# A change to a kernel

A Trainium2 kernel in raw Bass. Each change is traced through the code before it is run; then its result is given, and at the end why.

## The inputs

From the reference program:

~~~python
D_MODEL = 1024
BATCH = 1
SEQ = 512
DEPTH = 2
GRID_W = 64
CTX_LEN = 256
N_MIXERS = 2
N_SSD_LAYERS = (DEPTH + N_MIXERS - 1) // N_MIXERS
N_ATTN_LAYERS = DEPTH // N_MIXERS
EPS = 1e-6
SSD_EXPAND = 2
D_INNER = SSD_EXPAND * D_MODEL
SSD_HEADDIM = 64
SSD_HEADS = D_INNER // SSD_HEADDIM
SSD_GROUPS = 8
SSD_HPG = SSD_HEADS // SSD_GROUPS
D_STATE = 128
CONV_W = 5
SSD_CHUNK = 128
CONV_DIM = D_INNER + 2 * SSD_GROUPS * D_STATE
SSD_IN_DIM = 2 * D_INNER + 2 * SSD_GROUPS * D_STATE + 2 * SSD_HEADS
HEAD_DIM = 64
N_Q_HEADS = D_MODEL // HEAD_DIM
N_KV_HEADS = 4
Q_PER_KV = N_Q_HEADS // N_KV_HEADS
D_ATTN = N_Q_HEADS * HEAD_DIM
QKV_DIM = (N_Q_HEADS + 2 * N_KV_HEADS) * HEAD_DIM
ROPE_AXIS_DIM = HEAD_DIM // 2
ROPE_THETA = 10000.0
Q_BLOCK = 128
N_EXPERTS = 16
D_EXPERT = D_MODEL
EC_CAPACITY = 2
DEPTH_2 = 1
CHUNK = 64
N_MEM = 256
BRANCH_WIDTH = 512
N_BRANCH = 3
LRU_WIDTH = BRANCH_WIDTH
LRU_BLOCKS = 8
LRU_BLOCK = LRU_WIDTH // LRU_BLOCKS
CONV_WIDTH = 4
LRU_C = 8.0
def setup_inputs(seed=0):
    out = dict(first_inputs(seed))
    for name, value in second_inputs(seed + 1).items():
        if name != "x":
            out[name + "_2"] = value
    return out
def setup_inputs(seed=0):
    import zlib
    import numpy as np
    out = dict(_drawn_inputs(seed))
    spreads = {}
    factors = {'attn_q_norm_w': 8.0,
     'attn_k_norm_w': 8.0,
     'lru_b_a_2': 22.642,
     'lru_b_x_2': 8.0,
     'pool_scale_2': 4.909,
     'b_gate_2': 8.0,
     'g_mix_post_2': 3.454,
     'g_mem_pre_2': 4.44,
     'g_mem_kv_2': 2.959,
     'g_mem_post_2': 13.894,
     'g_ffn_pre_2': 11.422,
     'g_ffn_post_2': 22.021}
    for name, (base, spread) in spreads.items():
        noise = np.random.default_rng([zlib.crc32(name.encode()), seed]).standard_normal(out[name].shape)
        drawn = base * np.exp(spread * noise) if base else spread * noise
        out[name] = __import__('jax').numpy.asarray(drawn.astype(out[name].dtype))
    for name, factor in factors.items():
        out[name] = (out[name] * factor).astype(out[name].dtype)
    return out
~~~

## The kernel

This version passes the check below. Parts that the changes do not touch are left out, as marked.

~~~python
from contextlib import ExitStack
import numpy as np
import concourse.bass as bass
from concourse import mybir
F32 = mybir.dt.float32
F32R = mybir.dt.float32r
BF16 = mybir.dt.bfloat16
ALU = mybir.AluOpType
ACT = mybir.ActivationFunctionType
AX = mybir.AxisListType
P = 128
D = 1024
KD = D // P
LAT, CTX = 512, 256
NL, NC = LAT // P, CTX // P
NT = NL + NC
TOK = LAT + CTX
EPS = 1e-6
HALF = 512
DI = 2048
H = 32
HD = 64
G = 8
HPG = H // G
# ... lines 25 to 29 left out
E = 16
NEG = -3.0e38
QH, KVH = 16, 4
# ... lines 33 to 35 left out
SLOTS = 3
# ... lines 37 to 39 left out
CUT = 2 * HALF
BLOCKS = SLOT // CUT
CUTS = 4
# ... lines 43 to 47 left out
def flat(ap):
    return ap.rearrange("p a b -> p (a b)")
# ... lines 50 to 58 left out
        self.ends = []
        self.hi, self.lo = env.hi, env.lo
# ... lines 61 to 66 left out
        first, before = len(self.ends), self.marks
# ... lines 68 to 72 left out
        before, blocks_before, out = self.marks, self.blocks_p, []
# ... lines 74 to 85 left out
        k, ks, cols, _ = blocks[m]
# ... lines 87 to 90 left out
        src, hi = views[k][:, ks, cols], self.part(self.hi, m, ks, cols)
# ... lines 92 to 95 left out
        k, ks, cols, _ = blocks[m]
        hi, lo = self.part(self.hi, m, ks, cols), self.part(self.lo, m, ks, cols)
# ... lines 98 to 116 left out
    def load_to(self, sp, end):
        while self.loaded < min(end, self.limit):
            k = self.loaded
            if k >= SLOTS:
                for sem, count in self.ends[k - SLOTS]:
                    sp.wait_ge(sem, count)
            src = self.plan[k]
            sp.dma_start(self.view(k, src.shape[1], src.shape[2]), src).then_inc(self.landed[k % SLOTS], 16)
            self.loaded += 1
# ... lines 126 to 143 left out
    def block(self, c, b):
        return self.slots[c][:, b * CUT:(b + 1) * CUT]
class Stage:
    def __init__(self, env, base):
        self.env = env
        self.at = base
    def __enter__(self):
        self.es = ExitStack()
        self.bank = self.env.sem_banks[self.env.stage % 2]
# ... lines 153 to 156 left out
    def sb(self, name, shape):
        size = int(np.prod(shape[1:]))
        self.at += size
        assert self.at <= AREA, (name, self.at)
        return carve(self.env, self.at - size, shape)
    def sbr(self, name, shape, dtype=F32R):
        self.at = -(-self.at // 8) * 8
        self.at += int(np.prod(shape[1:]))
        return carve_r(self.env, f"{name}_{self.env.stage}", self.at - int(np.prod(shape[1:])), shape, dtype)
    def sem(self, name):
        num = self.bank[self.n]
        self.n += 1
        return self.es.enter_context(self.env.nc.semaphore(f"{name}_{self.env.stage}", num))
    def block(self):
        b = self.es.enter_context(self.env.nc.Block())
        other = self.other
        @b.gpsimd
        def _(pool):
            pool.sem_clear(range(other[0], other[-1] + 1))
        return b
# ... lines 177 to 187 left out
def carve_r(env, name, at, shape, dtype=F32R):
# ... lines 189 to 208 left out
        tiles = -(-total // P)
        rows = st.sb("param_rows", [P, tiles, P])
        loaded, masks, turned = st.sem("rows_loaded"), st.sem("masks_made"), st.sem("rows_turned")
        copied = st.sem("columns_copied")
        pieces = []
        at = 0
# ... lines 215 to 223 left out
        block = st.block()
        ps = env.ps
        @block.sync
        def _(sp):
            sp.wait_ge(masks, 1)
            for src, t, r, k in pieces:
                sp.dma_start(rows[r:r + k, t, :], src).then_inc(loaded, 16)
            sp.dma_start(env.dtb[:], ins["ssd_dt_bias"].rearrange("a b c -> a (b c)")
                         .partition_broadcast(P)).then_inc(loaded, 16)
            env.ring_.load_to(sp, SLOTS)
            sp.wait_ge(loaded, 16 * (len(pieces) + 1))
# ... lines 235 to 260 left out
        def _(pe):
            pe.wait_ge(masks, 2)
            pe.wait_ge(loaded, 16 * (len(pieces) + 1))
            for t in range(tiles):
                pe.transpose(ps[:, t, 0:P], rows[:, t, :], env.ident[:]).then_inc(turned, 1)
        @block.vector
        def _(dve):
            for t in range(tiles):
                dve.wait_ge(turned, t + 1)
                dve.tensor_copy(env.cols[:, t * P:(t + 1) * P], ps[:, t, 0:P]).then_inc(copied, 1)
        @block.scalar
        def _(act):
            act.wait_ge(copied, 1)
            for v in range(2):
                act.activation(env.cond[:, :, v], env.cols[:, 8 * v:8 * v + 8], ACT.Silu)
def col(env, name, i=0):
# ... lines 277 to 279 left out
    ps, ring = env.ps, env.ring_
# ... lines 281 to 283 left out
        bias = st.sb("ada_bias", [2, 6 * D])
        bias_in, added, turned, stored = st.sem("bias_in"), st.sem("bias_added"), st.sem("mod_turned"), st.sem("mod_stored")
        first, m0 = ring.take([1] * n_chunks)
        block = st.block()
        @block.sync
        def _(sp):
            sp.dma_start(bias, env.ins["ada_b"][layer, :].partition_broadcast(2)).then_inc(bias_in, 16)
            ring.load_to(sp, first + n_chunks + SLOTS)
            sp.wait_ge(added, n_chunks)
            sp.dma_start(env.mod_dram[layer, :, :], mod).then_inc(stored, 16)
            sp.wait_ge(stored, 16)
# ... lines 295 to 331 left out
        mm = pe.matmul(out, a, b, start=start and n == 0, stop=stop and n == 2)
    return mm
def norm_turn(env, base, src, hT, groups, width=D, token_out=None, load=None, keep=None, ssd=False):
    parts = isinstance(hT, tuple)
    ps, ring = env.ps, env.ring_
# ... lines 337 to 347 left out
        xn = token_out if token_out is not None else st.sb("scaled", [P, nt, width])
        x_in, squared, eps_in, rooted = st.sem("x_in"), st.sem("squared"), st.sem("eps_in"), st.sem("rooted")
        scaled, turned = st.sem("rows_scaled"), st.sem("turned")
        out = [st.sem("even_features_out"), st.sem("odd_features_out")]
        t0 = groups[0][0]
        whole = st.sb("features", [P, 2, HALF]) if parts else None
        kept = st.sem("copy_kept")
        parted, inverse = st.sem("parts_made"), st.sem("rstd_ready")
# ... lines 356 to 358 left out
        block = st.block()
# ... lines 360 to 378 left out
        def _(pool):
            if ssd:
                pool.wait_ge(d_in, 16)
                for i in range(nt):
                    pool.wait_ge(xt_in[i % 2], 16 * (i // 2 + 1))
                    v = xb[:, i % 2, :].rearrange("p (h e) -> p h e", e=HD)
                    pool.tensor_tensor(v, v, dsk.unsqueeze(2).broadcast_to([P, H, HD]), ALU.mult).then_inc(dx, 1)
# ... lines 386 to 486 left out
    ps, ring, ins = env.ps, env.ring_, env.ins
# ... lines 488 to 502 left out
        conv, silu, turned, filed = st.sem("convolved"), st.sem("activated"), st.sem("turned"), st.sem("filed")
        tm_out = [st.sem("even_token_tiles_stored"), st.sem("odd_token_tiles_stored")]
        fm_out = [st.sem("even_features_stored"), st.sem("odd_features_stored")]
        two = [slice(2 * b, 2 * b + 2) for b in range(4)]
# ... lines 507 to 515 left out
        block = st.block()
# ... lines 517 to 562 left out
            def turn(f):
                pe.wait_ge(silu, f + 1)
                if f >= 2:
                    pe.wait_ge(filed, f - 1)
                b = 4 + 2 * (f % 2)
                src = sx[:, f % 2, :]
                for i in range(NT):
                    tr = pe.transpose(ps[:, b + i // 4, (i % 4) * P:(i % 4 + 1) * P], src[:, i * P:(i + 1) * P], env.ident[:])
                tr.then_inc(turned, 1)
# ... lines 572 to 587 left out
        def _(pool):
            ring.cut(pool, blocks, views)
# ... lines 590 to 664 left out
    ps = env.ps
# ... lines 666 to 681 left out
        sums, sums_e, sums_v = st.sem("sums"), st.sem("sums_exp"), st.sem("sums_neg")
# ... lines 683 to 686 left out
        block = st.block()
# ... lines 688 to 842 left out
def project_add(env, base, X, hT, kd, tiles, gate=None, norm=None, load=None):
    parts = isinstance(hT, tuple)
    ps, ring = env.ps, env.ring_
# ... lines 846 to 848 left out
        rows = gate[1] if gate else [norm]
# ... lines 850 to 853 left out
        rows_in, copied, eps_in, rooted, squared = (st.sem("rows_in"), st.sem("products_out"), st.sem("eps_in"),
                                                    st.sem("rooted"), st.sem("squared"))
# ... lines 856 to 868 left out
        block = st.block()
        @block.gpsimd
        def _(pool):
            if parts:
                ring.cut_rest(pool, cuts, views)
        @block.sync
        def _(sp):
            for j, r in enumerate(rows):
                sp.dma_start(spread[:, j, :], r.partition_broadcast(P)).then_inc(rows_in, 16)
            for i, s in load or ():
                sp.dma_start(X[:, i, :], s).then_inc(x_in, 16)
            ring.load_to(sp, len(ring.ends) + SLOTS)
# ... lines 881 to 951 left out
    ps = env.ps
    feed = env.feed
    segs = [(0, NL)] + ([(NL, NC)] if nt > NL else [])
    rows = 16 if nt == NL else 48
    rounds = PICK[0] // 8
    with Stage(env, X_END) as st:
        xn = st.sb("scaled", [P, nt, D])
# ... lines 959 to 964 left out
        shift = st.sb("logit_shift", [P, 2, E])
# ... lines 966 to 968 left out
        left = [st.sb(f"left_to_pick{i}", [rows, LAT]) for i in range(2)]
        val, at = st.sb("picked_values", [rows, PICK[0]]), st.sb("picked_at", [rows, PICK[0]])
# ... lines 971 to 973 left out
        inverse, scaled, stored = st.sem("rstd_ready"), st.sem("rows_scaled"), st.sem("rows_stored")
        turned, out_a, out_v = st.sem("turned"), st.sem("even_halves_out"), st.sem("odd_halves_out")
        router, shifted, logit = st.sem("router_ready"), st.sem("shift_summed"), st.sem("logits_done")
        centred, exped, cleared, aff_s = st.sem("centred"), st.sem("exp_done"), st.sem("affinities_cleared"), st.sem("aff_ready")
        by_expert, picked, by_slot = st.sem("aff_turned"), st.sem("picks_ready"), st.sem("picks_turned")
        block = st.block()
        @block.sync
        def _(sp):
            sp.dma_start(rw, env.ins["moe_router_w"][layer].rearrange("(k p) e -> p k e", p=P)).then_inc(w_in, 16)
            for c in range(CHUNKS):
                feed.load(sp, layer, 0, c)
            for i in range(nt):
                sp.wait_ge(scaled, i + 1)
                sp.dma_start(env.xn_dram[layer][i * P:(i + 1) * P, :], xn[:, i, :]).then_inc(stored, 16)
            sp.dma_start(env.sum_dram[layer][0:nt * P, :].rearrange("(t p) d -> p t d", p=P), X[:, 0:nt, :]).then_inc(stored, 16)
            sp.wait_ge(stored, 16 * (nt + 1))
        @block.gpsimd
        def _(pool):
            pool.memset(aff, -1.0).then_inc(cleared, 1)
        @block.tensor
        def _(pe):
            def turn(i):
                for h in range(2):
                    b = 2 * (i % 3) + h
                    if i >= 3:
                        pe.wait_ge((out_a, out_v)[h], i - 2)
                    for k in range(4):
                        a = (4 * h + k) * P
                        tr = pe.transpose(ps[:, b, k * P:(k + 1) * P], X[:, i, a:a + P], env.ident[:])
                    tr.then_inc(turned, 1)
# ... lines 1004 to 1110 left out
def experts(env, layer, X, nt):
    ps, ring, feed = env.ps, env.ring_, env.feed
    segs = [(0, PICK[0], 0)] + ([(PICK[0], PICK[1], 1)] if nt > NL else [])
    S = sum(s[1] for s in segs)
# ... lines 1115 to 1117 left out
    with Stage(env, 0) as st:
# ... lines 1119 to 1122 left out
        scale, shift = st.sb("slot_scales", [P, KD, S]), st.sb("slot_shifts", [P, KD, S])
# ... lines 1124 to 1130 left out
        turned, moded, xgh_s, xgl_s = (st.sem("gathered_turned"), st.sem("gathered_modulated"), st.sem("gathered_high"),
                                       st.sem("gathered_low"))
        high, low_v, low_p, used = st.sem("high_parts"), st.sem("low_by_dve"), st.sem("low_by_pool"), st.sem("parts_used")
# ... lines 1134 to 1136 left out
        block = st.block()
        part = lambda x, more, m: x[:, m % DEEP, :] if m % DEEP < CUTS else more[:, m % DEEP - CUTS, :]
        hi, lo = (lambda m: part(env.hi, hi2, m)), (lambda m: part(env.lo, lo2, m))
# ... lines 1140 to 1189 left out
        def _(pe):
# ... lines 1191 to 1219 left out
            def turn_gathered(e):
                pe.wait_ge(gathered[e % 2], g0 + 16 * (e // 2 + 1))
                for k in range(KD):
                    tr = pe.transpose(ps[:, 2 + k // 4, (k % 4) * S:(k % 4 + 1) * S], rows_in[e % 2][:, k * P:(k + 1) * P],
# ... lines 1224 to 1347 left out
def project(env, base, jobs):
    ps, ring = env.ps, env.ring_
    with Stage(env, base) as st:
        left = st.sem("sums_copied")
# ... lines 1352 to 1355 left out
        block = st.block()
        @block.sync
        def _(sp):
            ring.load_to(sp, len(ring.ends) + SLOTS)
        @block.gpsimd
        def _(pool):
            ring.cut_rest(pool, cuts, views)
        @block.tensor
        def _(pe):
            g = m = 0
            for kd, _, blocks in jobs:
                for ks, cols, groups in blocks:
                    pe.wait_ge(ring.low_p, b0 + m + 1)
                    hi, lo = (ring.part(x, m, ks, cols) for x in (ring.hi, ring.lo))
# ... lines 1370 to 1382 left out
        def _(act):
            g, marks = 0, m0
            m = ring.cut_after(act, cuts, views, 0, m0)
            for kd, _, blocks in jobs:
                for ks, _, groups in blocks:
# ... lines 1388 to 1391 left out
                    for _, rows, n, copies in groups:
                        marks += 1
                        act.wait_ge(ring.done, marks)
                        copies(act, ps[0:rows, g % 8, 0:n]).then_inc(left, 1)
                        g += 1
                    m = ring.cut_after(act, cuts, views, m, marks)
ALL_K = slice(0, KD)
# ... lines 1399 to 1409 left out
def turn(env, base, src, hT, nt, kd):
    ps = env.ps
    with Stage(env, base) as st:
        turned, left = st.sem("turned"), st.sem("copied")
        block = st.block()
        @block.tensor
        def _(pe):
            for k in range(kd):
                if k >= 8:
                    pe.wait_ge(left, k - 7)
                for t in range(nt):
                    tr = pe.transpose(ps[:, k % 8, t * P:(t + 1) * P], src[:, t, k * P:(k + 1) * P], env.ident[:])
                tr.then_inc(turned, 1)
        @block.vector
        def _(dve):
            for k in range(kd):
                dve.wait_ge(turned, k + 1)
                dve.tensor_copy(hT[:, k, :], ps[:, k % 8, 0:nt * P]).then_inc(left, 1)
        @block.sync
        def _(sp):
            env.ring_.load_to(sp, len(env.ring_.ends) + SLOTS)
def attend(env, base, steps, scale, width):
    ps = env.ps
    most = max(s[2] for s in steps)
    masked = any(s[3] is not None for s in steps)
    with Stage(env, base) as st:
        prob = st.sb("probabilities", [P, 2, most])
        pT = st.sb("probabilities_turned", [P, 2, most])
        sm = st.sb("masked_scores", [P, 2, most]) if masked else None
        stat = st.sb("row_stats", [P, 4, 4])
        score, shift, prob_s, turned = st.sem("scores"), st.sem("shift_ready"), st.sem("probabilities"), st.sem("turned")
        pT_a, pT_v, outs, left = (st.sem("turned_copied_by_act"), st.sem("turned_copied_by_dve"), st.sem("outputs"),
                                  st.sem("outputs_left"))
        block = st.block()
        @block.sync
        def _(sp):
            env.ring_.load_to(sp, len(env.ring_.ends) + SLOTS)
        @block.tensor
        def _(pe):
            def scores(n):
                q, k, keys = steps[n][:3]
                if n >= 2:
                    pe.wait_ge(prob_s, n - 1)
                    pe.wait_ge(shift, n - 1)
                for a in range(0, keys, HALF):
                    b = min(a + HALF, keys)
                    mm = pe.matmul(ps[:, 2 * (n % 2) + a // HALF, 0:b - a], q, k[:, a:b], start=True, stop=True)
                mm.then_inc(score, 1)
            def turn_probabilities(n):
                pe.wait_ge(prob_s, n + 1)
                if n >= 1:
                    pe.wait_ge(pT_a, n)
                    pe.wait_ge(pT_v, n)
                for t in range(steps[n][2] // P):
                    tr = pe.transpose(ps[:, 4 + t // 4, (t % 4) * P:(t % 4 + 1) * P], prob[:, n % 2, t * P:(t + 1) * P], env.ident[:])
                tr.then_inc(turned, 1)
            def output(n):
                keys, values = steps[n][2], steps[n][4]
                kt = keys // P
                if n >= 2:
                    pe.wait_ge(left, n - 1)
                pe.wait_ge(pT_a, n + 1)
                pe.wait_ge(pT_v, n + 1)
                for t in range(kt):
                    mm = pe.matmul(ps[:, 6 + n % 2, 0:width], pT[:, n % 2, t * P:(t + 1) * P], values[t], start=t == 0, stop=t == kt - 1)
                mm.then_inc(outs, 1)
# ... lines 1476 to 1483 left out
        def _(act):
            def copy_turned(n):
                act.wait_ge(turned, n + 1)
                w = min(steps[n][2], HALF)
                act.activation(pT[:, n % 2, 0:w], ps[:, 4, 0:w], ACT.Copy).then_inc(pT_a, 1)
            for n, (_, _, keys, mask, _, _) in enumerate(steps):
                act.wait_ge(shift, n + 1)
                if n >= 2:
                    act.wait_ge(turned, n - 1)
                if n >= 4:
                    act.wait_ge(left, n - 3)
                src = sm[:, n % 2, 0:keys] if mask is not None else ps[:, 2 * (n % 2):2 * (n % 2) + 2, :].rearrange("p a b -> p (a b)")[:, 0:keys]
                act.activation(prob[:, n % 2, 0:keys], src, ACT.Exp, scale=scale, bias=stat[:, n % 4, 1:2],
                               accum_out=stat[:, n % 4, 2:3])
# ... lines 1498 to 1502 left out
        def _(dve):
            def copy_turned(n):
                keys = steps[n][2]
                dve.wait_ge(turned, n + 1)
                if keys > HALF:
                    dve.tensor_copy(pT[:, n % 2, HALF:keys], ps[:, 5, 0:keys - HALF]).then_inc(pT_v, 1)
                else:
                    dve.drain().then_inc(pT_v, 1)
            def finish(n):
                dve.reciprocal(stat[:, n % 4, 3:4], stat[:, n % 4, 2:3])
                dve.drain()
                dve.wait_ge(outs, n + 1)
                dve.tensor_scalar(steps[n][5], ps[:, 6 + n % 2, 0:width], stat[:, n % 4, 3:4], None, ALU.mult).then_inc(left, 1)
            for n, (_, _, keys, mask, _, _) in enumerate(steps):
                dve.wait_ge(score, n + 1)
# ... lines 1518 to 1526 left out
                dve.tensor_scalar(stat[:, n % 4, 1:2], stat[:, n % 4, 0:1], -scale, None, ALU.mult).then_inc(shift, 1)
# ... lines 1528 to 1534 left out
def attend_heads(env, base, heads, keys, scale, width):
    ps = env.ps
    kt, n_steps = keys // P, NL * len(heads)
    with Stage(env, base) as st:
        prob = st.sb("probabilities", [P, 2, keys])
        pT = st.sb("probabilities_turned", [P, 2, kt * LAT])
        stat = st.sb("row_stats", [P, 4, 4])
        score, shift, exped, prob_s = st.sem("scores"), st.sem("shift_ready"), st.sem("exponentials"), st.sem("probabilities")
        turned, pT_a, pT_v = st.sem("turned"), st.sem("turned_copied_by_act"), st.sem("turned_copied_by_dve")
        outs, high, left = st.sem("outputs"), st.sem("outputs_high"), st.sem("outputs_left")
        block = st.block()
# ... lines 1546 to 1550 left out
        def _(sp):
            env.ring_.load_to(sp, len(env.ring_.ends) + SLOTS)
        @block.tensor
        def _(pe):
            def scores(n):
                q, k = heads[n // NL][:2]
                if n >= 2:
                    pe.wait_ge(exped, n - 1)
                    pe.wait_ge(shift, n - 1)
# ... lines 1560 to 1563 left out
                mm.then_inc(score, 1)
            def turn_probabilities(n):
                pe.wait_ge(prob_s, n + 1)
                if n >= 1:
                    pe.wait_ge(pT_a, n)
                    if kt > 4:
                        pe.wait_ge(pT_v, n)
                for t in range(kt):
                    tr = pe.transpose(ps[:, 4 + t // 4, (t % 4) * P:(t % 4 + 1) * P], prob[:, n % 2, t * P:(t + 1) * P], env.ident[:])
                tr.then_inc(turned, 1)
            def output(h):
                if h >= 2:
                    pe.wait_ge(left, h - 1)
                pe.wait_ge(pT_a, NL * (h + 1))
                if kt > 4:
                    pe.wait_ge(pT_v, NL * (h + 1))
# ... lines 1580 to 1582 left out
                mm.then_inc(outs, 1)
# ... lines 1584 to 1593 left out
        def _(act):
            def copy_turned(n):
                act.wait_ge(turned, n + 1)
                act.activation(turned_place(n, 0, first_kt),
                               ps[:, 4, 0:first_kt * P].rearrange("p (k q) -> p k q", k=first_kt), ACT.Copy).then_inc(pT_a, 1)
            def leave(h):
                act.wait_ge(outs, h + 1)
                act.activation(heads[h][3][0], ps[0:width, 6 + h % 2, :], ACT.Copy).then_inc(high, 1)
            for n in range(n_steps):
                act.wait_ge(shift, n + 1)
                if n >= 2:
                    act.wait_ge(turned, n - 1)
                src = ps[:, 2 * (n % 2):2 * (n % 2) + 2, :].rearrange("p a b -> p (a b)")[:, 0:keys]
                act.activation(prob[:, n % 2, :], src, ACT.Exp, scale=scale, bias=stat[:, n % 4, 1:2], accum_out=stat[:, n % 4, 2:3])
                act.drain().then_inc(exped, 1)
                if n >= 1:
                    copy_turned(n - 1)
                if n >= NL + 2 and (n - 1) % NL == 1:
                    leave((n - 1) // NL - 1)
            copy_turned(n_steps - 1)
            leave(len(heads) - 1)
        @block.vector
        def _(dve):
            def normalise(n):
                dve.wait_ge(exped, n + 1)
                dve.reciprocal(stat[:, n % 4, 3:4], stat[:, n % 4, 2:3])
                dve.drain()
                dve.tensor_scalar(prob[:, n % 2, :], prob[:, n % 2, :], stat[:, n % 4, 3:4], None, ALU.mult).then_inc(prob_s, 1)
            def copy_turned(n):
                if kt > 4:
                    dve.wait_ge(turned, n + 1)
                    dve.tensor_copy(turned_place(n, 4, kt),
                                    ps[:, 5, 0:(kt - 4) * P].rearrange("p (k q) -> p k q", k=kt - 4)).then_inc(pT_v, 1)
            def leave(h):
                dve.wait_ge(high, h + 1)
                hi, lo = heads[h][3]
                dve.tensor_tensor(lo, ps[0:width, 6 + h % 2, :], hi, ALU.subtract).then_inc(left, 1)
            def maximum(n):
                dve.wait_ge(score, n + 1)
                s = ps[:, 2 * (n % 2):2 * (n % 2) + 2, :].rearrange("p a b -> p (a b)")[:, 0:keys]
                dve.tensor_reduce(stat[:, n % 4, 0:1], s, AX.X, ALU.max)
                dve.drain()
                dve.tensor_scalar(stat[:, n % 4, 1:2], stat[:, n % 4, 0:1], -scale, None, ALU.mult).then_inc(shift, 1)
            maximum(0)
            for n in range(n_steps):
                normalise(n)
                if n + 1 < n_steps:
                    maximum(n + 1)
                copy_turned(n)
# ... lines 1643 to 1648 stand in the diff
    with Stage(env, base) as st:
        sq = st.sb("squares", [P, NL * D])
        sq2 = st.sb("products", [P, NL * D])
        kk = st.sb("keys_twice", [P, NT, KVH * P])
        ss = st.sb("head_rms", [P, n_q + n_k])
        wq, wk = st.sb("q_weight", [P, HD]), st.sb("k_weight", [P, HD])
        cos, sin = st.sb("cos", [P, NL, HD // 2]), st.sb("sin", [P, NL, HD // 2])
        w_in, eps_in, rooted, ready = st.sem("weights_in"), st.sem("eps_in"), st.sem("rooted"), st.sem("heads_ready")
        turned, left = st.sem("turned"), st.sem("copied")
        block = st.block()
        k = kv[:, :, 0:KVH * HD]
        heads = lambda x: x.rearrange("p t (h e) -> p t h e", e=HD)
        @block.sync
        def _(sp):
            sp.dma_start(wq, ins["attn_q_norm_w"][0].partition_broadcast(P)).then_inc(w_in, 16)
            sp.dma_start(wk, ins["attn_k_norm_w"][0].partition_broadcast(P)).then_inc(w_in, 16)
            sp.dma_start(cos, ins["rope_cos"].rearrange("(t p) c -> p t c", p=P)).then_inc(w_in, 16)
            sp.dma_start(sin, ins["rope_sin"].rearrange("(t p) c -> p t c", p=P)).then_inc(w_in, 16)
            env.ring_.load_to(sp, len(env.ring_.ends) + SLOTS)
        @block.scalar
        def _(act):
            act.wait_ge(eps_in, 1)
            act.activation(ss, ss, ACT.Sqrt).then_inc(rooted, 1)
        @block.vector
        def _(dve):
            dve.wait_ge(w_in, 64)
            flat_q = flat(q)
            dve.tensor_tensor(sq, flat_q, flat_q, ALU.mult)
            s2 = sq2[:, 0:NT * KVH * HD].rearrange("p (t c) -> p t c", t=NT)
            dve.tensor_tensor(s2, k, k, ALU.mult)
            dve.drain()
            dve.tensor_reduce(ss[:, 0:n_q], sq.rearrange("p (n e) -> p n e", e=HD), AX.X, ALU.add)
            dve.tensor_reduce(ss[:, n_q:], sq2[:, 0:NT * KVH * HD].rearrange("p (n e) -> p n e", e=HD), AX.X, ALU.add)
            dve.drain()
            dve.tensor_scalar(ss, ss, 1.0 / HD, EPS, ALU.mult, ALU.add).then_inc(eps_in, 1)
# ... lines 1684 to 1695 left out
            for x, nh in ((q, QH), (k, KVH)):
                for t in range(NL):
                    shape = [P, nh, half]
                    xt = x[:, t, :].rearrange("p (h e) -> p h e", e=HD)
                    lo, hi = xt[:, :, 0:half], xt[:, :, half:HD]
# ... lines 1701 to 1716 left out
            for j in range(QH // 2):
                dve.wait_ge(turned, n + 1)
                dve.tensor_copy(qT[:, j, :], ps[:, 2 * (n % 4), :]).then_inc(left, 1)
                n += 1
            for g in range(KVH):
                dve.wait_ge(turned, n + 1)
                b = 2 * (n % 4)
                dve.tensor_copy(kT[:, g, :], ps[:, b:b + 2, :].rearrange("p a b -> p (a b)")[:, 0:TOK]).then_inc(left, 1)
                n += 1
        @block.tensor
        def _(pe):
            pe.wait_ge(ready, 1)
            n = 0
            for src, nt, m in ((q, NL, QH // 2), (kk, NT, KVH)):
                for j in range(m):
                    if n >= 4:
                        pe.wait_ge(left, n - 3)
                    for t in range(nt):
                        tr = pe.transpose(ps[:, 2 * (n % 4) + t // 4, (t % 4) * P:(t % 4 + 1) * P], src[:, t, j * P:(j + 1) * P],
                                          env.ident[:])
                    tr.then_inc(turned, 1)
                    n += 1
def norm_rows(env, base, X, nt, weight):
    with Stage(env, base) as st:
        junk = st.sb("squares", [P, D])
        ss = st.sb("mean_square", [P, nt])
        row = st.sb("weight_rows", [P, D])
        w_in, squared, eps_in, rooted = st.sem("weight_in"), st.sem("squared"), st.sem("eps_in"), st.sem("rooted")
        block = st.block()
        @block.sync
        def _(sp):
            sp.dma_start(row, weight.partition_broadcast(P)).then_inc(w_in, 16)
        @block.scalar
        def _(act):
            for t in range(nt):
                act.drain()
                act.activation(junk, X[:, t, :], ACT.Square, scale=float(D) ** -0.5, accum_out=ss[:, t:t + 1]).then_inc(squared, 1)
            act.wait_ge(eps_in, 1)
            act.activation(ss, ss, ACT.Sqrt).then_inc(rooted, 1)
        @block.vector
        def _(dve):
            dve.wait_ge(squared, nt)
            dve.tensor_scalar(ss, ss, EPS, None, ALU.add).then_inc(eps_in, 1)
            dve.wait_ge(rooted, 1)
            dve.reciprocal(ss, ss)
            dve.drain()
            dve.wait_ge(w_in, 16)
            for t in range(nt):
                dve.scalar_tensor_tensor(X[:, t, :], X[:, t, :], ss[:, t:t + 1], row, ALU.mult, ALU.mult)
PAD3, PAD15 = TAPS2 - 1, 15
def recurrence(env, base, lx, gate, yT):
    ps, ins = env.ps, env.ins
    with Stage(env, base) as st:
# ... lines 1770 to 1777 left out
        sums, sig, th, done = st.sem("gate_sums"), st.sem("sigmoids"), st.sem("tanh_sqrt"), st.sem("tile_done")
        block = st.block()
        @block.sync
        def _(sp):
            sp.wait_ge(zeroed, 1)
            for m, name in enumerate(("lru_w_a_2", "lru_w_x_2")):
                for b in range(2):
                    src = ins[name][0].rearrange("(c b) i j -> b i c j", b=2)[b]
                    dst = wg[b * 64:(b + 1) * 64, m, :].rearrange("p (c j) -> p c j", c=4)[:, :, b * 64:(b + 1) * 64]
                    sp.dma_start(dst, src).then_inc(w_in, 16)
            env.ring_.load_to(sp, len(env.ring_.ends) + SLOTS)
        @block.tensor
        def _(pe):
            pe.wait_ge(w_in, 64)
            for c in range(4):
                pe.wait_ge(conv, c + 1)
                if c >= 2:
                    pe.wait_ge(sig, c - 1)
                for m in range(2):
                    mm = pe.matmul(ps[:, 2 * (c % 2) + m, :], wg[:, m, c * P:(c + 1) * P], ua[:, c, :], start=True, stop=True)
                mm.then_inc(sums, 1)
        @block.scalar
        def _(act):
            act.wait_ge(neg, 1)
            act.activation(sp_[1], sp_[1], ACT.Exp).then_inc(ex, 1)
# ... lines 1803 to 1856 left out
def index_masks(env, base, qi, ki, wi, mask, pl, yT):
    ps = env.ps
    heads, chunk, top_k = 8, 64, 128
    with Stage(env, base) as st:
        r = st.sb("relu", [P, 2, LAT])
        both = st.sb("scores_and_left_to_pick", [P, 2, 2, LAT])
        sc, work = both[:, 0], both[:, 1]
        both = both.rearrange("p a b c -> p (a b c)")
        sums_v = [both[:, n * (PAD15 + LAT):(n + 1) * (PAD15 + LAT)] for n in range(2)]
        top = st.sb("top8", [P, 8])
        w8 = st.sb("weights", [P, NL, heads])
        wp = st.sb("w_pool", [P, 4, P])
        sums = [st.sb(f"window_sum{i}", [P, PAD15 + LAT]) for i in range(2)]
# ... lines 1870 to 1874 left out
        block = st.block()
        order = [(t, h) for t in range(NL) for h in range(heads)]
        @block.sync
        def _(sp):
            sp.dma_start(wp, env.ins["w_pool_2"][0].rearrange("g c d -> c g d")).then_inc(w_in, 16)
            env.ring_.load_to(sp, len(env.ring_.ends) + SLOTS)
# ... lines 1881 to 1907 left out
        def _(pool):
            pool.wait_ge(counted, 1)
            for g in (0, 1):
                window(pool, g, sums).then_inc(ready, 1)
        @block.scalar
        def _(act):
            for n, (t, h) in enumerate(order):
                act.wait_ge(logit, n + 1)
                if n >= 2:
                    act.wait_ge(used, n - 1)
                act.activation(r[:, n % 2, 0:(t + 1) * P], ps[:, n % 4, 0:(t + 1) * P], ACT.Relu, scale=64 ** -0.5).then_inc(relu, 1)
            for g in range(4):
                act.wait_ge(mixed, g + 1)
                act.activation(yT[:, g, :], ps[:, 4 + g, :], ACT.Copy, scale=col(env, "pool_scale_2", g))
        @block.vector
        def _(dve):
# ... lines 1924 to 1931 left out
            for t in range(NL):
                keys = (t + 1) * P
                s = sc[:, t % 2, 0:keys]
                dve.drain()
                for h in range(heads):
# ... lines 1937 to 1939 left out
                    else:
                        dve.scalar_tensor_tensor(s, r[:, n % 2, 0:keys], w8[:, t, h:h + 1], s, ALU.mult, ALU.add).then_inc(used, 1)
# ... lines 1942 to 1959 left out
def merge(env, base, h, branches, acc, merged):
    ps, ring = env.ps, env.ring_
    with Stage(env, base) as st:
# ... lines 1963 to 1968 left out
        block = st.block()
        @block.sync
        def _(sp):
            ring.load_to(sp, len(ring.ends) + SLOTS)
        @block.tensor
        def _(pe):
            for c in range(6):
                dg, n = c // 3, c % 3
                for f in range(4):
# ... lines 1978 to 1981 left out
                    hi, lo = (ring.part(x, m, ALL_K, tile(f)) for x in (ring.hi, ring.lo))
# ... lines 1983 to 1994 left out
        def _(pool):
            ring.cut_rest(pool, cuts, views)
        @block.scalar
        def _(act):
            n_ = ring.cut_after(act, cuts, views, 0, m0)
            for c in range(6):
                dg, n = c // 3, c % 3
                for f in range(4):
                    act.wait_ge(ring.done, m0 + 8 * c + f + 1)
                    if c >= 1:
                        act.wait_ge(used, 4 * (c - 1) + f + 1)
                    act.activation(gs[:, f, :], ps[:, f, :], ACT.Sigmoid, bias=col(env, "b_gate_2", n * KD + dg * 4 + f)).then_inc(sig, 1)
                    n_ = ring.cut_after(act, cuts, views, n_, m0 + 8 * c + f + 1)
        @block.vector
        def _(dve):
            for c in range(6):
                dg, n = c // 3, c % 3
                for f in range(4):
# ... lines 2013 to 2022 left out
                    if n == 2:
                        hi, lo = (x[:, dg * 4 + f, :] for x in merged)
# ... lines 2025 to 2028 left out
def ffn_hidden(env, base, h, a):
    ps, ring = env.ps, env.ring_
    tiles = FF // P
    sizes = [min(4, tiles - 4 * c) for c in range(-(-tiles // 4))]
    with Stage(env, base) as st:
        sg = st.sb("silu_gate", [P, 4, LAT])
        whole = st.sbr("hidden", [P, 2, LAT], F32)
# ... lines 2036 to 2038 left out
        block = st.block()
        @block.sync
        def _(sp):
            ring.load_to(sp, len(ring.ends) + SLOTS)
        @block.tensor
        def _(pe):
            for c, m in enumerate(sizes):
                for part in range(2):
                    for f in range(m):
# ... lines 2048 to 2051 left out
                        hi, lo = (ring.part(x, n, ALL_K, tile(f)) for x in (ring.hi, ring.lo))
# ... lines 2053 to 2057 left out
        def _(pool):
            ring.cut_rest(pool, cuts, views)
# ... lines 2060 to 2072 left out
        def _(dve):
            for c, m in enumerate(sizes):
                for f in range(m):
                    dve.wait_ge(ring.done, m0 + 8 * c + m + f + 1)
                    dve.wait_ge(act_s, 4 * c + f + 1)
                    w, hi, lo = whole[:, f % 2, :], a[0][:, 4 * c + f, :], a[1][:, 4 * c + f, :]
# ... lines 2079 to 2083 left out
def store(env, X, out):
    with Stage(env, X_END) as st:
        stored = st.sem("stored")
        block = st.block()
        @block.sync
        def _(sp):
            sp.dma_start(out[0].rearrange("(t p) d -> p t d", p=P), X[:, 0:NL, :]).then_inc(stored, 16)
            sp.wait_ge(stored, 16)
def build(nc, ins, out):
    env = Env()
    env.nc, env.ins, env.out, env.stage, env.col_at = nc, ins, out, 0, {}
    def dram(name, shape):
        return nc.dram_tensor(name, shape, F32).ap()
    env.mod_dram = dram("mod_rows_dram", (2, 2, 6 * D))
    env.rows_dram = dram("rows_dram", (NL, P, D))
    env.xn_dram = [dram(f"normed_rows{i}", (n, D)) for i, n in enumerate((TOK, LAT))]
    env.sum_dram = [dram(f"summed_rows{i}", (n, D)) for i, n in enumerate((TOK, LAT))]
    env.z_dram = dram("z_dram", (NT, P, DI))
    env.x_dram = dram("x_dram", (NT, P, DI))
    env.b_dram = dram("b_dram", (NT, P, G * NS))
    env.bt_dram = dram("bt_dram", (P, G, TOK))
    env.ct_dram = dram("ct_dram", (P, G, TOK))
    def kview(w, cols):
        return w[:, cols].rearrange("(k p) n -> p k n", p=P)
    with ExitStack() as es:
        sb = lambda name, shape: es.enter_context(nc.sbuf_tensor(name, shape, F32))
# ... lines 2110 to 2112 left out
        env.hi = es.enter_context(nc.sbuf_tensor("weights_high", [P, CUTS, CUT], F32R))
        env.lo = es.enter_context(nc.sbuf_tensor("weights_low", [P, CUTS, CUT], F32R))
# ... lines 2115 to 2124 left out
        env.landed = [es.enter_context(nc.semaphore(f"slot{i}_landed")) for i in range(SLOTS)]
# ... lines 2126 to 2129 left out
        env.added = es.enter_context(nc.semaphore("expert_rows_added"))
# ... lines 2131 to 2172 left out
        X = carve(env, 0, [P, NT, D])
# ... lines 2174 to 2179 left out
        t.hh, t.hl = (carve_r(env, "h_parts", base + n * KD * TOK, [P, KD, TOK]) for n in range(2))
        xin = [(i, ins["x"][0, i * P:(i + 1) * P, :]) for i in range(NL)]
        xin += [(NL + i, ins["ctx"][0, i * P:(i + 1) * P, :]) for i in range(NC)]
        b1 = base + 2 * KD * TOK
# ... lines 2184 to 2186 left out
        t.y = carve(env, base, [P, NT, DI])
        ssd_scan(env, t, base + NT * DI)
        t.yT = carve(env, base + NT * DI, [P, 2 * KD, TOK])
        nw = lambda k: col(env, "ssd_norm_w", k)
        norm_turn(env, base + 2 * NT * DI, t.y, t.yT, [(0, NL, nw, None), (NL, NC, nw, None)], width=DI, token_out=t.y, ssd=True)
        md = env.mod_dram
        project_add(env, base + 2 * NT * DI, X, t.yT, 2 * KD, list(range(NT)),
                    gate=(lambda i: int(i >= NL), [md[0, 0, 2 * D:3 * D], md[0, 1, 2 * D:3 * D]]), load=xin)
        moe(env, 0, X, NT)
        modulation(env, 1)
        q, kv = carve(env, X_END, [P, NL, D]), carve(env, X_END + NL * D, [P, NT, HALF])
        at = X_END + NL * D + NT * HALF
        hp = tuple(carve_r(env, "h_parts", at + n * KD * TOK, [P, KD, TOK]) for n in range(2))
        norm_turn(env, at + 2 * KD * TOK, X, hp, [(0, NL, mc(1, 0), mc(0, 0)), (NL, NC, mc(1, 1), mc(0, 1))])
        half = slice(0, HALF)
        jobs = [(KD, HALF, tokens(hp, half, [(t_, copy_to(q[:, t_, n * HALF:(n + 1) * HALF])) for t_ in range(NL)]))
                for n in range(2)]
        jobs.append((KD, HALF, tokens(hp, half, [(t_, copy_to(kv[:, t_, :])) for t_ in range(NT)])))
        project(env, at + 2 * KD * TOK, jobs)
        qT, kT = carve(env, at, [P, QH // 2, LAT]), carve(env, at + QH // 2 * LAT, [P, KVH, TOK])
# ... lines 2207 to 2218 stand in the diff
        NLD = NL * D
        hp = tuple(carve_r(env, "h_parts", (1 + n) * NLD, [P, KD, LAT]) for n in range(2))
        norm_turn(env, 3 * NLD, X, hp, [(0, NL, lambda k: col(env, "g_mix_pre_2", k), None)])
        spent = at = 3 * NLD
        part, place = {}, {}
        for name, shape in (("lx", [P, 4, PAD3 + LAT]), ("gate", [P, 4, LAT]), ("pool", [P, 4, PAD15 + LAT]), ("q", [P, 4, LAT]),
                            ("qi", [P, 4, LAT]), ("k", [P, LAT]), ("ki", [P, LAT]), ("v", [P, NL, HD]), ("wi", [P, NL, 8]),
                            ("ya", [P, 4, LAT]), ("yb", [P, 4, LAT]), ("yc", [P, 4, LAT])):
            part[name], place[name] = carve(env, at, shape), at
            at += int(np.prod(shape[1:]))
        all_ = slice(0, LAT)
        def wide(name, pad, func=ACT.Copy):
            def copies(f):
                dst = part[name][:, f, pad:pad + LAT]
                def go(act, s):
                    if pad:
                        act.activation(part[name][:, f, 0:pad], s[:, 0:pad], ACT.Copy, scale=0.0)
                    return act.activation(dst, s, func)
                return go
            return (KD, HALF, [features(hp, tile(f), all_, copies(f)) for f in range(4)])
        def twice(dst):
            def copies(act, s):
                act.activation(dst[0:HD, :], s, ACT.Copy)
                return act.activation(dst[HD:P, :], s, ACT.Copy)
            return features(hp, slice(0, HD), all_, copies)
        jobs = [wide("lx", PAD3), wide("gate", 0, ACT.Gelu_apprx_tanh), wide("pool", PAD15), wide("q", 0)]
        jobs.append((KD, 2 * HD, [twice(part["k"])]
                     + tokens(hp, slice(HD, 2 * HD), [(t_, copy_to(part["v"][:, t_, :])) for t_ in range(NL)])))
        jobs.append(wide("qi", 0))
        jobs.append((KD, HD + 8, [twice(part["ki"])]
                     + tokens(hp, slice(HD, HD + 8), [(t_, copy_to(part["wi"][:, t_, :])) for t_ in range(NL)])))
# ... lines 2250 to 2255 left out
        for t_ in range(NL):
            for h in range(8):
                b, keys = slice((h % 2) * HD, (h % 2 + 1) * HD), (t_ + 1) * P
# ... lines 2259 to 2265 left out
        NM = 2
# ... lines 2267 to 2272 left out
        qT, kT, v = carve(env, at, [P, 4, LAT]), carve(env, at + 4 * LAT, [P, 4, NM * P]), carve(env, at + 6 * LAT, [P, NM, LAT])
        oT = tuple(carve_r(env, "outputs_parts", at + (8 + 4 * n) * LAT, [P, 4, LAT]) for n in range(2))
# ... lines 2275 to 2279 left out
        heads = [(qT[:, h, :], kT[:, h, :], [v[:, m, h * P:(h + 1) * P] for m in range(NM)], tuple(x[:, h, :] for x in oT)) for h in range(4)]
# ... lines 2281 to 2317 left out
~~~

## The check

Each version is built for the chip and then run in the instruction-level simulator with its race detector on. The run must end, and the outputs must be finite and agree with the reference within bounds. A version can fail by a data race, a semaphore race, a deadlock, NaN or inf, wrong values, a read of memory that it has not written, or a refusal by the build. The simulator fills memory that was never written with NaN and refuses most reads of bytes that still belong to an earlier tile.

## Change 1, to the kernel above

~~~diff
--- before.py
+++ after.py
@@ -1643,6 +1643,147 @@
                 if n >= NL and n % NL == 2:
                     leave(n // NL - 1)
             leave(len(heads) - 1)
+def attend_pairs(env, base, pairs, keys, scale):
+    ps = env.ps
+    kt = keys // P
+    n_units = NL * len(pairs)
+    with Stage(env, base) as st:
+        prob = st.sb("probabilities", [P, 2, 2 * keys])
+        pT = st.sb("probabilities_turned", [P, 2, 2 * keys])
+        whole = st.sb("outputs", [P, 2, 2 * P])
+        stat = st.sb("row_stats", [P, 4, 4])
+        score, shift, exped = st.sem("scores"), st.sem("shifts_ready"), st.sem("exponentials")
+        inverse, turned = st.sem("inverses_ready"), st.sem("banks_turned")
+        pT_a, pT_v = st.sem("turned_copied_by_act"), st.sem("turned_copied_by_dve")
+        outs, scaled, high, left = st.sem("outputs"), st.sem("outputs_scaled"), st.sem("outputs_high"), st.sem("outputs_left")
+        block = st.block()
+        def spot(n, a, b):
+            return flat(ps[:, 3 * (n % 2):3 * (n % 2) + 3, :])[:, a:b]
+        head = lambda r: slice(r * keys, (r + 1) * keys)
+        one = lambda n, r, i: stat[:, 2 * (n % 2) + r, i:i + 1]
+        by_act = lambda n: 1 + n % 2
+        def copied(n):
+            acts = sum(by_act(m) for m in range(n + 1))
+            return (pT_a, acts), (pT_v, 3 * (n + 1) - acts)
+        @block.sync
+        def _(sp):
+            env.ring_.load_to(sp, len(env.ring_.ends) + SLOTS)
+        @block.tensor
+        def _(pe):
+            def scores(n):
+                qs, ks = pairs[n // NL][0:2]
+                i = slice(n % NL * P, (n % NL + 1) * P)
+                if n >= 2:
+                    for sem, count in copied(n - 2):
+                        pe.wait_ge(sem, count)
+                for r, a, b in ((0, 0, HALF), (1, 2 * keys - HALF, 2 * keys), (0, HALF, keys), (1, keys, 2 * keys - HALF)):
+                    mm = pe.matmul(spot(n, a, b), qs[r][:, i], ks[r][:, a - r * keys:b - r * keys], start=True, stop=True,
+                                   skip_group_check=True)
+                mm.then_inc(score, 1)
+            def turn(n):
+                for t in range(2 * kt):
+                    if t == 0:
+                        pe.wait_ge(exped, 2 * n + 1)
+                    if t == 4:
+                        pe.wait_ge(exped, 2 * n + 2)
+                    tr = pe.transpose(spot(n, t * P, (t + 1) * P), prob[:, n % 2, t * P:(t + 1) * P], env.ident[:])
+                    if t % 4 == 3:
+                        tr.then_inc(turned, 1)
+            def output(n):
+                vs, m = pairs[n // NL][2], n // 2
+                if n % 2 == 0 and m >= 2:
+                    pe.wait_ge(scaled, m - 1)
+                for sem, count in copied(n):
+                    pe.wait_ge(sem, count)
+                a = n % 2 * P
+                rows = [slice(r * HD, (r + 1) * HD) for r in range(2)]
+                for t in range(kt):
+                    for r in range(2):
+                        b = r * keys + t * P
+                        pe.matmul(ps[rows[r], 6 + m % 2, a:a + P], vs[t], pT[:, n % 2, b:b + P], start=t == 0, stop=t == kt - 1,
+                                  skip_group_check=True)
+                pe.wait_ge(inverse, n + 1)
+                for r in range(2):
+                    mm = pe.matmul(ps[rows[r], 6 + m % 2, 2 * P + a:3 * P + a], one(n, r, 3).broadcast_to([P, HD]), env.ident[:],
+                                   start=True, stop=True, skip_group_check=True)
+                if n % 2 == 1:
+                    mm.then_inc(outs, 1)
+            scores(0)
+            for n in range(n_units):
+                if n + 1 < n_units:
+                    scores(n + 1)
+                turn(n)
+                if n >= 1:
+                    output(n - 1)
+            output(n_units - 1)
+        @block.scalar
+        def _(act):
+            def exponentials(n):
+                act.wait_ge(shift, n + 1)
+                if n >= 2:
+                    act.wait_ge(turned, 3 * (n - 1))
+                for r in range(2):
+                    act.activation(prob[:, n % 2, head(r)], spot(n, r * keys, (r + 1) * keys), ACT.Exp, scale=scale,
+                                   bias=one(n, r, 1), accum_out=one(n, r, 2)).then_inc(exped, 1)
+            def copy_turned(n):
+                for b in range(by_act(n)):
+                    s = slice(b * HALF, (b + 1) * HALF)
+                    act.wait_ge(turned, 3 * n + b + 1)
+                    act.activation(pT[:, n % 2, s], spot(n, s.start, s.stop), ACT.Copy).then_inc(pT_a, 1)
+            def leave(m):
+                act.wait_ge(scaled, m + 1)
+                p, a = m // 2, m % 2 * 2 * P
+                act.activation(pairs[p][3][0][:, a:a + 2 * P], whole[:, m % 2, :], ACT.Copy).then_inc(high, 1)
+            exponentials(0)
+            for n in range(n_units):
+                copy_turned(n)
+                if n + 1 < n_units:
+                    exponentials(n + 1)
+                if n % 2 == 0 and n >= 2:
+                    leave(n // 2 - 1)
+            leave(n_units // 2 - 1)
+        @block.vector
+        def _(dve):
+            def maxima(n):
+                dve.wait_ge(score, n + 1)
+                dve.tensor_reduce(stat[:, 2 * (n % 2):2 * (n % 2) + 2, 0], spot(n, 0, 2 * keys).rearrange("p (r k) -> p r k", r=2),
+                                  AX.X, ALU.max)
+                dve.drain()
+                dve.tensor_scalar(stat[:, 2 * (n % 2):2 * (n % 2) + 2, 1], stat[:, 2 * (n % 2):2 * (n % 2) + 2, 0], -scale, None,
+                                  ALU.mult).then_inc(shift, 1)
+            def invert(n):
+                dve.wait_ge(exped, 2 * n + 2)
+                dve.reciprocal(stat[:, 2 * (n % 2):2 * (n % 2) + 2, 3], stat[:, 2 * (n % 2):2 * (n % 2) + 2, 2]).then_inc(inverse, 1)
+            def copy_turned(n):
+                for b in range(by_act(n), 3):
+                    s = slice(b * HALF, (b + 1) * HALF)
+                    dve.wait_ge(turned, 3 * n + b + 1)
+                    dve.tensor_copy(pT[:, n % 2, s], spot(n, s.start, s.stop)).then_inc(pT_v, 1)
+            def scale_out(m):
+                dve.wait_ge(outs, m + 1)
+                if m >= 2:
+                    dve.wait_ge(high, m - 1)
+                b = ps[:, 6 + m % 2, :]
+                dve.tensor_copy(whole[:, m % 2, :], b[:, 2 * P:4 * P])
+                dve.drain()
+                dve.tensor_tensor(whole[:, m % 2, :], b[:, 0:2 * P], whole[:, m % 2, :], ALU.mult).then_inc(scaled, 1)
+            def leave(m):
+                dve.wait_ge(high, m + 1)
+                p, a = m // 2, m % 2 * 2 * P
+                hi, lo = (x[:, a:a + 2 * P] for x in pairs[p][3])
+                dve.tensor_tensor(lo, whole[:, m % 2, :], hi, ALU.subtract).then_inc(left, 1)
+            maxima(0)
+            for n in range(n_units):
+                if n + 1 < n_units:
+                    maxima(n + 1)
+                invert(n)
+                copy_turned(n)
+                if n % 2 == 0 and n >= 2:
+                    scale_out(n // 2 - 1)
+                if n % 2 == 1 and n >= 3:
+                    leave(n // 2 - 1)
+            scale_out(n_units // 2 - 1)
+            leave(n_units // 2 - 1)
 def qk_prepare(env, base, q, kv, qT, kT):
     ps, ins = env.ps, env.ins
     n_q, n_k = NL * QH, NT * KVH
@@ -2207,12 +2348,12 @@
         top = at + QH // 2 * LAT + KVH * TOK
         qk_prepare(env, top, q, kv, qT, kT)
         oT = carve_r(env, "outputs_high", X_END, [P, KD, LAT]), carve_r(env, "outputs_low", top, [P, KD, LAT])
-        heads = []
-        for h in range(QH):
-            b, g = slice((h % 2) * HD, (h % 2 + 1) * HD), h // (QH // KVH)
+        pairs, halves_ = [], [slice(r * HD, (r + 1) * HD) for r in range(2)]
+        for p in range(QH // 2):
+            g = 2 * p // (QH // KVH)
             vs = [kv[:, t_, KVH * HD + g * HD:KVH * HD + (g + 1) * HD] for t_ in range(NT)]
-            heads.append((qT[b, h // 2, :], kT[b, g, :], vs, tuple(x[b, h // 2, :] for x in oT)))
-        attend_heads(env, top + KD * LAT, heads, TOK, HD ** -0.5, HD)
+            pairs.append(([qT[b, p, :] for b in halves_], [kT[b, g, :] for b in halves_], vs, tuple(x[:, p, :] for x in oT)))
+        attend_pairs(env, top + KD * LAT, pairs, TOK, HD ** -0.5)
         project_add(env, at, X, oT, KD, list(range(NL)), gate=(lambda i: 0, [env.mod_dram[1, 0, 2 * D:3 * D]]))
         moe(env, 1, X, NL)
         norm_rows(env, X_END, X, NL, ins["final_norm_w"])
~~~

### Trace

1. The diff in order.
 - New `attend_pairs`: SBUF tiles `prob` and `pT` [128, 2, 1536], `whole` [128, 2, 256] and `stat` [128, 4, 4], plus eleven semaphores.
 - `spot(n, a, b)`: PSUM banks 0-2 for even n, banks 3-5 for odd n. Outputs go to banks 6 and 7.
 - PE: `scores`, `turn`, `output`. ACT: `exponentials`, `copy_turned`, `leave`. DVE: `maxima`, `invert`, `copy_turned`, `scale_out`, `leave`.
 - Call site: eight pairs replace sixteen heads; keys = 768, kt = 6, n_units = 32.

2. Space. The new tiles take 3072 + 3072 + 512 + 16 = 6672 words. The old function took 1536 + 6144 + 16 = 7696 from the same base, so the area shrinks. Semaphores rise from ten to eleven, while the routing stage names at least sixteen from the same kind of bank.

3. Call site shapes. `qT[b, p, :]` with b = 0:64 and 64:128 gives heads 2p and 2p+1. For p = 7, g = 14 // 4 = 3, matching the old h // 4. The output `x[:, p, :]` holds both heads by partition half, as the old `x[b, h // 2, :]` did.

4. Scores pieces for n = 0. They are (r0, 0:512) in bank 0, (r1, 1024:1536) in bank 2, (r0, 512:768) in bank 1 and (r1, 768:1024) in bank 1. Key slices are 0:512, 256:768, 512:768 and 0:256, so every column is covered once and no piece crosses a bank. Each is a single `start=True` matmul, so clearing bits in bank 1 loses no data.

5. Do two pieces meet in one bank from different parts of the array? Head 0 contracts over partitions 0-63 and head 1 over 64-127, so these are different row tiles. Pieces three and four are adjacent on the queue, both write bank 1 on all 128 partitions, and no line stands between them: `for r, a, b in (... (0, HALF, keys), (1, keys, 2 * keys - HALF))`. The Trainium skill's PSUM page says different row tiles may not access one bank at the same time, that software must order them, and that such writes raise a collision at four or more columns. Here 256 columns each are written. The tensor-engine page says matmuls on different row groups overlap, starting about 4 ns apart. In-order completion therefore does not separate the two write streams. Queue order alone does not answer this.

6. Does something else split them? The only semaphore action is `mm.then_inc(score, 1)` after piece four. The waits on `copied(n - 2)` come before piece one. Nothing closes step 5; it recurs in all 32 units, in bank 1 or bank 4. The old loop wrote one head per step, and consecutive steps used other banks.

7. Bank reuse by `turn`. t = 0..3 writes bank 0 after `exped` 2n+1, when head 0's exponential has read columns 0:768. t = 4 waits for 2n+2, so banks 1 and 2 are free of both exponentials. The maxima finished before `shift`. `turned` rises at t = 3, 7, 11, three per unit.

8. `copied(n)` counts. For n = 0, ACT 1 and DVE 2; n = 1, ACT 3 and DVE 3; n = 31, ACT 48 and DVE 48. `by_act` gives ACT one bank on even units and two on odd ones, so the counts match. ACT and DVE copy different banks.

9. SBUF reuse. `prob` slot n % 2 is rewritten after `turned` 3(n-1), the full count of unit n-2. `pT` slot n % 2 is rewritten after `turned` of unit n, and `output(n - 2)` precedes `turn(n)` on PE, where matmuls complete in order.

10. `stat` column 3: can `invert(n + 2)` overwrite what `output(n)` still reads? `maxima(n + 3)` comes first on DVE and needs `scores(n + 3)`, issued after `output(n)`. For the last unit, 31, no maxima exists, but `scale_out(14)` at trip 30 waits `outs` 15, which `output(29)` raises. That wait covers the missing case. Column 2 is rewritten only after `shift` of n+2, which follows `invert(n)` on DVE.

11. Output banks. `rows[r]` puts the two heads in quadrants 0-1 and 2-3 with K = 128, so these are column tiles of one bank, which is allowed. `start` at t = 0 clears only the writing quadrants, and later `start=True` matmuls come after the open sums end. The broadcast inverse times identity gives inv[q] in every row, at columns 256 + a. Two units fill all 512 columns before `outs` rises. Reuse at m = 2 waits `scaled` 1, so the DVE has read that bank.

12. `scale_out` copies columns 256:512 to `whole`, drains, then multiplies one PSUM input by one SBUF input, which is legal. Slot reuse at m = 2 waits `high` 1, and `leave(0)` precedes it on DVE at trip 3, with the `dve.drain()` of later `maxima` between them. ACT's `leave(m)` waits `scaled` m+1 and DVE's waits `high` m+1.

13. Progress at trip n = 2: PE runs `scores(3)`, needing copies of unit 1; `turn(2)`, needing `exped` 6; then `output(1)`, needing `inverse` 2. DVE's `scale_out(0)` needs `outs` 1 from that output; ACT's `leave(0)` needs `scaled` 1 after it. No cycle forms. At the end `output(31)` raises `outs` 16, `scale_out(15)` follows, then both leaves.

14. Weighing. The softmax arithmetic, waits and buffer reuse hold. The one open place is step 5: two concurrent row tiles into bank 1 or 4, in the first unit already. Whether the race check models row tiles or accepts PE queue order is not stated in the lines. By the hardware rule it is an unordered bank conflict, so the forecast is a PSUM data race, with a sizeable chance of passing if queue order counts.

Verdict before the run: it fails with a data race (chance of passing: 43 in 100).

### Result

The version failed with a data race.

~~~text
PsumBankConflict: PSUM bank conflict (core 0): PE WRITE(ps) and the earlier PE WRITE(ps) both use PSUM bank 1, partitions 0-31, and nothing orders them: the earlier instruction is PE instruction #7257 and engine PE is only synchronized with PE instructions through #7254. PSUM collision: two Tensor Engine matmuls from different row tiles (stationary operands at SBUF partitions 0 and 64, tiling mode 64x128) write the same PSUM bank quadrant (partitions 0-127 and 0-127) without ordering. The PE array runs different row tiles of one tiling mode concurrently; on trn2 this is NRT error 1004 (PSUM_COLLISION) at 4 or more fp32 columns per matmul and silently wrong sums at 1-2 columns.
Prior Instruction I-16145 :  PE Matmult out=[dt.float32@ps_set+512:[[4096, 128], [1, 256]]] in=[dt.float32@area_set+17920:[[34848, 64], [1, 256]], dt.float32@area_set+13312:[[34848, 64], [1, 128]]] start_tensor_calc=True stop_tensor_calc=True tile_size=(64, 128) tile_position=(0, 0) 
Current Instruction I-16146 :  PE Matmult out=[dt.float32@ps_set+768:[[4096, 128], [1, 256]]] in=[dt.float32@area_set+2247680:[[34848, 64], [1, 256]], dt.float32@area_set+2243584:[[34848, 64], [1, 128]]] start_tensor_calc=True stop_tensor_calc=True tile_size=(64, 128) tile_position=(64, 0)  update:S[scores_14]++1
~~~

## Trying a fix

Step 5 found this fault and step 6 that nothing closes it: I-16145 is piece three (head 0, tile position (0, 0)) and I-16146 piece four (head 1, (64, 0)), both 256 columns of bank 1. A repair can make piece four wait on piece three's completion; queue order does not count.

~~~diff
--- before.py
+++ after.py
@@ -1654,4 +1654,5 @@
         stat = st.sb("row_stats", [P, 4, 4])
         score, shift, exped = st.sem("scores"), st.sem("shifts_ready"), st.sem("exponentials")
+        shared = st.sem("shared_bank_scored")
         inverse, turned = st.sem("inverses_ready"), st.sem("banks_turned")
         pT_a, pT_v = st.sem("turned_copied_by_act"), st.sem("turned_copied_by_dve")
@@ -1677,7 +1678,11 @@
                     for sem, count in copied(n - 2):
                         pe.wait_ge(sem, count)
-                for r, a, b in ((0, 0, HALF), (1, 2 * keys - HALF, 2 * keys), (0, HALF, keys), (1, keys, 2 * keys - HALF)):
+                for r, a, b in ((0, HALF, keys), (1, 2 * keys - HALF, 2 * keys), (0, 0, HALF), (1, keys, 2 * keys - HALF)):
+                    if a == keys:
+                        pe.wait_ge(shared, n + 1)
                     mm = pe.matmul(spot(n, a, b), qs[r][:, i], ks[r][:, a - r * keys:b - r * keys], start=True, stop=True,
                                    skip_group_check=True)
+                    if a == HALF:
+                        mm.then_inc(shared, 1)
                 mm.then_inc(score, 1)
             def turn(n):
~~~

The pieces now start at columns 512, 1024, 0 and 768. Only the first raises `shared` and only the last waits for n + 1, so the two writers of bank 1 or 4 are ordered, while neighbouring pieces still use different banks and row tiles. The increment precedes its wait on PE, so no deadlock arises. The stage has twelve semaphores, below routing's count. The remaining risk is a later fault in the new output path that the first stop hid. Chance of passing: 83 in 100.

The patched version passed the check.

The pass confirms that ordering the two writers of the shared bank closes the reported fault and that no later one stops the check; the patched version was not run on a chip. It is a cure: only piece four waits on `shared`, and that wait is on the other writer of its bank. It gives up the overlap of those two pieces. The printed output matmuls contract over all 128 partitions, so they need no such wait.

## Why change 1 failed

The rule is on the Trainium skill's PSUM page: different row tiles must not write one bank at the same time, and software has to order them. In-order completion does not supply that order. Before the change, each step of `attend_heads` scored one head, hence one row tile, and the next step used the other pair of banks. A chip would be harmed too: the page reports a collision error at this width.

The trace in hindsight. The forecast was right, by the right cause. Step 5 decided it, and step 6 showed that no wait stands between the two writes. Three counts that did not decide it hold as well: 6672 against 7696 words, 48 copies each for ACT and DVE at n = 31, and `outs` 15 from unit 29. The result settles the doubt left in step 14: the check does not accept PE queue order between different row tiles of one tiling mode that write the same PSUM bank quadrant. The patched version leaves the buffer reuse and counts of steps 7 to 13 unchanged, and passed. The trace named no second fault, and none showed.

To carry over. When a change packs matmuls of one tiling mode whose operands start at different SBUF partitions, such as 0 and 64, into the same 32-partition quadrant of one PSUM bank, look for a wait or an explicit drain that holds the second write until the first has completed, because TensorE queue order does not separate different row tiles of one tiling mode.
